# A change to a kernel

A Trainium2 kernel in raw Bass. Each change is traced through the code before it is run; then its result is given, and at the end why.

## The inputs

From the reference program:

~~~python
D_MODEL = 1024
BATCH = 1
SEQ = 512
DEPTH = 1
CONV_WIDTH = D_MODEL
CONV_K = 3
HEAD_DIM = 64
N_Q_HEADS = 8
N_KV_HEADS = 2
GQA_GROUP = N_Q_HEADS // N_KV_HEADS
WINDOW = 128
BLOCK = WINDOW
ROPE_THETA = 10000.0
Q_WIDTH = N_Q_HEADS * HEAD_DIM
KV_WIDTH = N_KV_HEADS * HEAD_DIM
D_FF = 2816
FFN_CONV_K = 3
EPS = 1e-5
IN_SIZES = (CONV_WIDTH, CONV_WIDTH, CONV_WIDTH, Q_WIDTH, KV_WIDTH, KV_WIDTH, D_MODEL, D_MODEL)
IN_WIDTH = sum(IN_SIZES)
IN_SPLITS = tuple(int(c) for c in np.cumsum(IN_SIZES)[:-1])
N_SB_HEADS = 8
N_FOX_HEADS = 8
SB_WIDTH = N_SB_HEADS * HEAD_DIM
FOX_WIDTH = N_FOX_HEADS * HEAD_DIM
MIX_WIDTH = SB_WIDTH + FOX_WIDTH
IN_WIDTH_2 = 3 * SB_WIDTH + 3 * FOX_WIDTH + N_FOX_HEADS
BLOCK_Q = 128
N_MOD = 9
EPS_2 = 1e-6
_drawn_inputs = setup_inputs
def setup_inputs(seed=0):
    out = dict(first_inputs(seed))
    for name, value in second_inputs(seed + 1).items():
        if name != "x":
            out[name + "_2"] = value
    return out
def setup_inputs(seed=0):
    import zlib
    import numpy as np
    out = dict(_drawn_inputs(seed))
    spreads = {}
    factors = {'b_attn_out': 4.341,
     'sinks': 5.548,
     'norm_ffn_w': 3.777,
     'ffn_conv_b': 5.4,
     'b_mod_2': 3.639,
     'g_ffn1_2': 6.342,
     'g_mix_2': 4.565,
     'g_q_2': 8.0,
     'g_k_2': 8.0,
     'g_ffn2_2': 7.942}
    for name, (base, spread) in spreads.items():
        noise = np.random.default_rng([zlib.crc32(name.encode()), seed]).standard_normal(out[name].shape)
        drawn = base * np.exp(spread * noise) if base else spread * noise
        out[name] = jnp.asarray(drawn.astype(out[name].dtype))
    for name, factor in factors.items():
        out[name] = (out[name] * factor).astype(out[name].dtype)
    return out
~~~

## The kernel

This version passes the check below. Parts that the changes do not touch are left out, as marked.

~~~python
from contextlib import ExitStack
import numpy as np
import concourse.bass as bass
from concourse import mybir
from concourse.alu_op_type import AluOpType as ALU
ACT = mybir.ActivationFunctionType
F32 = mybir.dt.float32
F32R = mybir.dt.float32r
I32 = mybir.dt.int32
AX_X = mybir.AxisListType.X
P = 128
SEQ = 512
TB = SEQ // P
D_MODEL = 1024
KC = D_MODEL // P
HEAD_DIM = 64
# ... lines 17 to 19 left out
N_SWA_HEADS = 8
IN1 = dict(cb=0, cc=1024, cx=2048, q=3072, k=3584, v=3712, gc=3840, ga=4864)
IN2 = dict(sq=0, sk=512, sv=1024, fq=1536, fk=2048, fv=2560, ff=3072)
N_FOX = 8
N_MOD = 9
# ... lines 25 to 28 left out
EPS1 = 1e-5
EPS2 = 1e-6
# ... lines 31 to 37 left out
SLOTS = 4
LN_EXP = "natural_log_exp_and_others"
# ... lines 40 to 44 left out
PACKED = ((0, 0, 512), (1, 512, 384), (2, 896, 384))
ATT_BANKS = ((2, 3, 4), (5, 6, 7))
N_STEPS = 8
N_SB = 4
HEAD_ORDER = (0, 1, 2, 3, 6, 4, 5, 7)
OPEN_STRIPS = 3
AUX = 7
# ... lines 52 to 61 stand in the diff
    _r = _t * P
    for _name, _n in _tile:
        VEC[_name] = _r
# ... lines 65 to 72 stand in the diff
    U[name] = len(UNITS)
    UNITS.extend(strips)
stage_units("qkv", [("w_in", IN1["q"] + c * P, 0, KC) for c in range(6)])
stage_units("conv", [("w_in", IN1[s] + t * P, 0, KC) for t in range(KC) for s in ("cc", "cx", "cb", "gc")])
# ... lines 77 to 87 left out
stage_units("gate_f", [("w_in_2", IN2["ff"] + N_FOX - P, 0, KC)])
stage_units("proj", [("w_in_2", IN2[s] + t * P, 0, KC) for names in (("sq", "sk", "sv"), ("fq", "fk", "fv")) for t in range(4) for s in names])
stage_units("w_o", [("w_o_2", t * P, 0, KC) for t in range(KC)])
# ... lines 91 to 97 stand in the diff
        Y_FILL[_f, _p] = 16 + _f * FF_TILES + sum(FF_PARTS[:_p])
def constants():
    c = np.zeros((P, N_CONST), np.float32)
    p, f = np.arange(P)[:, None], np.arange(P)[None, :]
    half = HEAD_DIM // 2
    c[:, C_IDENT:C_IDENT + P] = p == f
    c[:, C_ROT:C_ROT + P] = np.where(f % HEAD_DIM < half, -1.0 * (p == f + half), 1.0 * (p == f - half))
# ... lines 105 to 119 left out
def f32(t):
    return t.bitcast(F32)
def two_blocks(nc, d, out):
    ctx = ExitStack()
    with ctx:
        def sb(name, shape, dt=F32, stack=ctx):
            return stack.enter_context(nc.sbuf_tensor(name, shape, dt))
        def sem(name):
            return ctx.enter_context(nc.semaphore(name))
        w_hi = [sb(f"w_hi{n}", [P, KC, P], F32R) for n in range(SLOTS)]
        with ExitStack() as r0:
            w_raw = [sb(f"w_raw{n}", [P, KC, P], F32, r0) for n in range(SLOTS)]
        with ExitStack() as r0:
            w_lo = [sb(f"w_lo{n}", [P, KC, P], F32R, r0) for n in range(SLOTS)]
            ctx.push(r0.pop_all())
        x = sb("x", [P, KC, SEQ])
        vec = sb("vec", [P, 3 * P])
        consts = sb("consts", [P, N_CONST])
        ident = consts[:, C_IDENT:C_IDENT + P]
        ident_r = sb("ident_r", [P, P], F32R)
        ones = sb("ones", [P, P])
# ... lines 141 to 143 left out
        ones_neg = sb("ones_neg", [P, P], F32R)
        ones_r = sb("ones_r", [P, P], F32R)
        small = sb("small", [P, 40])
        sink_c = sb("sink_c", [P, N_SWA_HEADS])
        bf_c = sb("bf_c", [P, N_FOX])
        mod = sb("mod", [P, MOD_TILES])
        gains = sb("gains", [P, 6 * KC])
        c_act = sb("c_act", [P, KC])
        ssum = sb("ssum", [P, SEQ])
        rstd = sb("rstd", [P, SEQ])
        t_a = [sb(f"t_a{n}", [P, SEQ + 2]) for n in range(2)]
        t_b = [sb(f"t_b{n}", [P, SEQ]) for n in range(2)]
        sb("align", [P, 112])
        u_hi = sb("u_hi", [P, KC, SEQ], F32R)
        u_lo = sb("u_lo", [P, KC, SEQ], F32R)
        with ExitStack() as r1:
            heads = sb("heads", [P, 6, SEQ], F32, r1)
            fq, fk, nf = (sb(n, [P, SEQ], F32, r1) for n in ("fq", "fk", "nf"))
# ... lines 162 to 167 stand in the diff
        with ExitStack() as r2:
            x_in = sb("x_in", [P, TB, D_MODEL], F32, r2)
            vec_rows = sb("vec_rows", [P, 3, P], F32, r2)
        with ExitStack() as r2:
            mod_raw = [sb(f"mod_raw{n}", [P, D_MODEL], F32, r2) for n in range(MOD_RING)]
        with ExitStack() as r2:
# ... lines 174 to 188 left out
        with ExitStack() as r3:
# ... lines 190 to 196 left out
            with ExitStack() as r4:
# ... lines 198 to 200 left out
            ctx.push(r3.pop_all())
        ps = ctx.enter_context(nc.psum_tensor("ps", [P, 8, SEQ], F32))
        att = (att_a, att_b)
# ... lines 204 to 212 stand in the diff
        squared, summed, total_done, rstd_set = (sem(n) for n in ("squared", "summed", "total_done", "rstd_set"))
        normed, u_hi_set, u_lo_set, x_updated = (sem(n) for n in ("normed", "u_hi_set", "u_lo_set", "x_updated"))
        hidden_set, y_hi_set, y_lo_set, hidden_act = (sem(n) for n in ("hidden_set", "y_hi_set", "y_lo_set", "hidden_act"))
        hidden_pre = sem("hidden_pre")
        rotated, roped, v_turned, v_set, k_copied, kv_set = (
            sem(n) for n in ("rotated", "roped", "v_turned", "v_set", "k_copied", "kv_set"))
        q_hi_set, q_lo_set, v_hi_set, v_lo_set = (sem(n) for n in ("q_hi_set", "q_lo_set", "v_hi_set", "v_lo_set"))
        w_scored, w_peak, w_exped, w_prob, w_turned, w_valued, w_out = (
            sem(n) for n in ("w_scored", "w_peak", "w_exped", "w_prob", "w_turned", "w_valued", "w_out"))
        p_hi_set, p_lo_set = sem("p_hi_set"), sem("p_lo_set")
        o_hi_set, o_lo_set, gated, g_set, ga_set, at_set = (
            sem(n) for n in ("o_hi_set", "o_lo_set", "gated", "g_set", "ga_set", "at_set"))
        mod_in = [sem(f"mod_in{n}") for n in range(MOD_RING)]
        mod_taken, mod_turned, mod_set = sem("mod_taken"), sem("mod_turned"), sem("mod_set")
        f_set, f_turned, f_sum, f_log, f_exp, fc_summed, fc_set, fc_turned, nf_set, aux_set = (
            sem(n) for n in ("f_set", "f_turned", "f_sum", "f_log", "f_exp", "fc_summed", "fc_set", "fc_turned", "nf_set", "aux_set"))
        proj_v, pv_turned = sem("proj_v"), sem("pv_turned")
# ... lines 230 to 237 left out
        def bank(b):
            return ps[:, b, :]
        def ubank(u):
            return ps[:, 3 if u == U["w_o"] + 2 else u % 2, :]
# ... lines 242 to 249 left out
        EPS_COL = {EPS1: small[:, 0:1], EPS2: small[:, 1:2]}
        v_t = t_a[0][:, 2:2 + SEQ]
        pos32 = t_a[0][:, 2:2 + SEQ]
        ang, rnd, cos_t, sin_t = att_a[:, 0:SEQ], att_a[:, SEQ:2 * SEQ], att_b[:, 0:SEQ], att_b[:, SEQ:2 * SEQ]
        w_mod = d["w_mod_2"][0]
        out_tok = out[0].rearrange("(t p) n -> p t n", p=P)
        GAIN = {"mix": lambda c: vcol("norm_mix_w", c), "ffn0": lambda c: vcol("norm_ffn_w", c)}
        SHIFT = {"mix": None, "ffn0": None}
        for _s, _name in enumerate(("ffn1", "mix2", "ffn2")):
# ... lines 259 to 277 stand in the diff
                    if m < MOD_RING:
                        e.wait_ge(hidden_set, KC)
                    else:
                        e.wait_ge(mod_taken, m - MOD_RING + 1)
                    e.dma_start(mod_raw[m % MOD_RING][:, :], w_mod[k * P:(k + 1) * P, s0:s0 + D_MODEL]).then_inc(mod_in[m % MOD_RING], 16)
        def scalar(e):
            own = [0]
            def after_own(ins):
                ins.then_inc(act_own, 1)
                own[0] += 1
                e.wait_ge(act_own, own[0])
            cut = [0]
            def cut_hi(u):
                if u >= N_UNITS or u < cut[0]:
                    return
                assert u == cut[0]
                cut[0] += 1
                n_k = UNITS[u][3]
                e.wait_ge(raw_in[u % SLOTS], 16 * (u // SLOTS + 1))
                e.activation(w_hi[u % SLOTS][:, 0:n_k, :], w_raw[u % SLOTS][:, 0:n_k, :], ACT.Copy).then_inc(hi_cut, 1)
            def squares(which, ready):
                n0 = SQ[which] * KC
                for c in range(KC):
                    ready(c)
                    if n0 + c >= 2:
                        e.wait_ge(summed, n0 + c - 1)
                    e.activation(t_b[c % 2][:, :], x[:, c, :], ACT.Square).then_inc(squared, 1)
            def root(which):
                e.preload_act_table_set(LN_EXP)
                e.wait_ge(total_done, SQ[which] + 1)
                after_own(e.activation(rstd[:, :], bank(AUX), ACT.Ln, bias=EPS_COL[EPS_OF[which]], scale=1.0 / D_MODEL))
                e.activation(rstd[:, :], rstd[:, :], ACT.Exp, scale=-0.5).then_inc(rstd_set, 1)
            def norm(which, first_unit):
                cut_hi(first_unit + 2)
                root(which)
# ... lines 313 to 319 stand in the diff
                                 bias=SHIFT[which](c) if SHIFT[which] else 0.0).then_inc(u_hi_set, 1)
            def residual(u0, which=None):
                for c in range(KC):
                    u = u0 + c
                    cut_hi(u + 2)
                    if which:
                        e.wait_ge(bank_read[u % 2], u // 2 + 1)
# ... lines 327 to 367 stand in the diff
                e.wait_ge(k_copied, 2)
                e.activation(k1[:, kv, :], bank(2 + kv), ACT.Copy).then_inc(kv_set, 1)
            def stage_heads(n, q_src, k_src, v_src):
                for h in range(2):
                    rows = slice(HEAD_DIM * h, HEAD_DIM * (h + 1))
                    e.activation(q_hi[rows, h, :], q_src[rows, :], ACT.Copy, scale=SCALE).then_inc(q_hi_set, 1)
                e.activation(k_hi[:, 0, :], k_src, ACT.Copy).then_inc(q_hi_set, 1)
                if v_src is not None:
                    stage_values(v_src)
            def stage_values(v_src):
                for h in range(2):
                    cols = slice(HEAD_DIM * h, HEAD_DIM * (h + 1))
                    e.activation(v_hi[:, :, h, cols], v_src(h), ACT.Copy).then_inc(v_hi_set, 1)
            def win_exp(n, head):
                nm, den, es = small[:, 8:12], small[:, 12:16], small[:, 16:20]
                e.wait_ge(w_peak, n + 1)
                for b in range(TB):
                    reg = ps[:, 2 + b // 2, (b % 2) * W_N:(b % 2 + 1) * W_N]
                    e.activation(att_a[:, b * W_N:(b + 1) * W_N], reg, ACT.Exp, bias=nm[:, b:b + 1], accum_out=den[:, b:b + 1])
                e.activation(es, nm, ACT.Exp, bias=sink_c[:, head:head + 1]).then_inc(w_exped, 1)
            def win_cut(n):
                e.wait_ge(w_turned, n + 1)
                for b, at, w in ((4, 0, 512), (5, 512, 384)):
                    e.activation(w_p_hi[:, at:at + w], ps[:, b, 0:w], ACT.Copy).then_inc(p_hi_set, 1)
            e.wait_ge(row_landed, 32)
            for r in range(4):
                for j in range(2):
                    t = 2 * r + j
                    for s, sec in enumerate(("cc", "cx", "cb", "gc")):
                        step = 4 * j + s
                        u = U["conv"] + 4 * t + s
# ... lines 399 to 409 left out
                        if step == 5:
                            e.wait_ge(w_valued, 2 * r + 2)
                            e.activation(q1[:, r, :], bank(O_BANK), ACT.Copy).then_inc(w_out, 1)
# ... lines 413 to 478 left out
            def stage_q(q_src, n0):
                for h in range(2):
                    rows = slice(HEAD_DIM * h, HEAD_DIM * (h + 1))
# ... lines 482 to 484 left out
            def stage_k_each(k_src):
                for h in range(2):
                    rows = slice(HEAD_DIM * h, HEAD_DIM * (h + 1))
# ... lines 488 to 512 left out
            def fox_exp(i, n):
# ... lines 514 to 516 left out
                for b in range(TB):
                    j = TB - 1 - b
                    ins = e.activation(att[n][:, TRI_OFF[j]:TRI_OFF[j] + TRI_N[j]], tri(slot_banks(i, n), j), ACT.Exp,
                                       bias=nm[:, b:b + 1], accum_out=den[:, b:b + 1])
# ... lines 521 to 648 left out
        def vector(e):
            own = [0]
            def after_own(ins):
                ins.then_inc(dve_own, 1)
                own[0] += 1
                e.wait_ge(dve_own, own[0])
            cut = [0]
            def cut_lo(u):
                if u >= N_UNITS or u < cut[0]:
                    return
                assert u == cut[0]
                cut[0] += 1
                n_k = UNITS[u][3]
                e.wait_ge(hi_cut, u + 1)
                e.tensor_tensor(w_lo[u % SLOTS][:, 0:n_k, :], w_raw[u % SLOTS][:, 0:n_k, :], f32(w_hi[u % SLOTS][:, 0:n_k, :]), ALU.subtract).then_inc(lo_cut, 1)
            def add_square(which, c):
                n = SQ[which] * KC + c
                e.wait_ge(squared, n + 1)
                if c == 0:
                    if SQ[which]:
                        e.wait_ge(total_done, SQ[which])
                    e.tensor_copy(ssum[:, :], t_b[0][:, :]).then_inc(summed, 1)
                else:
                    e.wait_ge(summed, n)
# ... lines 673 to 679 stand in the diff
                    if SHIFT[which] is None:
                        e.tensor_tensor(u_lo[:, c, :], t_b[c % 2][:, :], f32(u_hi[:, c, :]), ALU.subtract).then_inc(u_lo_set, 1)
                    else:
                        e.scalar_tensor_tensor(out=u_lo[:, c, :], in0=t_b[c % 2][:, :], scalar=SHIFT[which](c), in1=f32(u_hi[:, c, :]),
                                               op0=ALU.add, op1=ALU.subtract).then_inc(u_lo_set, 1)
                cut_lo(first_unit + 2)
                e.wait_ge(rstd_set, SQ[which] + 1)
                e.wait_ge(summed, SQ[which] * KC + KC)
                for c in range(KC):
                    if c >= 2:
                        low(c - 2)
                        e.wait_ge(u_lo_set, f * KC + c - 1)
                    e.scalar_tensor_tensor(out=t_b[c % 2][:, :], in0=x[:, c, :], scalar=GAIN[which](c), in1=rstd[:, :],
                                           op0=ALU.mult, op1=ALU.mult).then_inc(normed, 1)
                low(KC - 2)
                low(KC - 1)
# ... lines 696 to 708 left out
            def mod_chunk(m):
# ... lines 710 to 714 left out
                if k == 0:
                    e.tensor_scalar(acc, r, c_act[:, 0:1], None, ALU.mult).then_inc(mod_taken, 1)
                else:
                    e.wait_ge(mod_taken, m)
                    e.scalar_tensor_tensor(out=acc, in0=r, scalar=c_act[:, k:k + 1], in1=acc, op0=ALU.mult, op1=ALU.add).then_inc(mod_taken, 1)
            def conv(dst, src, w_col, last_sem, bias=None):
                if bias is None:
                    after_own(e.tensor_scalar(dst, src[:, 2:2 + SEQ], w_col(2), None, ALU.mult))
                else:
# ... lines 724 to 748 stand in the diff
            for table, turn, add in ((sin_t, 0.0, 0.0), (cos_t, 0.25, TWO_PI / 4)):
                after_own(e.tensor_scalar(rnd, ang, 1.0 / TWO_PI, turn, ALU.mult, ALU.add))
                after_own(e.tensor_scalar(rnd, rnd, ROUND, None, ALU.add))
                after_own(e.tensor_scalar(rnd, rnd, ROUND, None, ALU.subtract))
                after_own(e.scalar_tensor_tensor(out=table, in0=rnd, scalar=-PI_A, in1=ang, op0=ALU.mult, op1=ALU.add))
                after_own(e.scalar_tensor_tensor(out=table, in0=rnd, scalar=-PI_B, in1=table, op0=ALU.mult, op1=ALU.add))
                if add:
                    after_own(e.tensor_scalar(table, table, add, None, ALU.add))
                e.tensor_scalar(table, table, 3.141592, -3.141592, ALU.min, ALU.max).then_inc(angle_set, 1)
            def rope(c):
                dst = q1[:, c, :] if c < 4 else k1[:, 0, :]
                e.wait_ge(rotated, c + 1)
                e.wait_ge(tables_set, 2)
# ... lines 762 to 769 left out
            def stage_heads(n, q_src, k_src, v_src):
                for h in range(2):
                    rows = slice(HEAD_DIM * h, HEAD_DIM * (h + 1))
# ... lines 773 to 784 left out
            def win_peak(n, head):
# ... lines 786 to 789 left out
                e.tensor_scalar(nm, mx, sink_c[:, head:head + 1], -1.0, ALU.max, ALU.mult).then_inc(w_peak, 1)
            def win_divide(n):
# ... lines 792 to 794 left out
                after_own(e.reciprocal(den, den))
                for b in range(TB):
                    w = att_a[:, b * W_N:(b + 1) * W_N]
                    ins = e.tensor_scalar(w, w, den[:, b:b + 1], None, ALU.mult)
                ins.then_inc(w_prob, 1)
            def cut_banks(pieces, n0):
                for i, (b, at, w) in enumerate(pieces):
                    e.wait_ge(p_hi_set, n0 + i + 1)
                    e.tensor_tensor(w_p_lo[:, at:at + w], ps[:, b, 0:w], f32(w_p_hi[:, at:at + w]), ALU.subtract).then_inc(p_lo_set, 1)
            e.wait_ge(row_landed, 32)
            for r in range(4):
                for j in range(2):
                    t = 2 * r + j
                    for s, sec in enumerate(("cc", "cx", "cb", "gc")):
                        step = 4 * j + s
                        u = U["conv"] + 4 * t + s
# ... lines 811 to 822 left out
                        if sec == "cx":
                            e.wait_ge(unit_done, u + 1)
                            e.wait_ge(bank_read[(u - 1) % 2], (u - 1) // 2 + 1)
                            e.scalar_tensor_tensor(out=t_a[j][:, 2:2 + SEQ], in0=ubank(u), scalar=vcol("b_in", IN1["cx"] // P + t), in1=y,
                                                   op0=ALU.add, op1=ALU.mult).then_inc(bank_read[u % 2], 1)
# ... lines 828 to 832 left out
                            e.scalar_tensor_tensor(out=y, in0=ubank(u), scalar=vcol("b_in", IN1["cb"] // P + t), in1=y,
                                                   op0=ALU.add, op1=ALU.mult).then_inc(bank_read[u % 2], 1)
# ... lines 835 to 839 left out
            for c in range(KC):
                u = U["conv_out"] + c
                cut_lo(u + 2)
                e.wait_ge(unit_done, u + 1)
                e.wait_ge(bank_read[(U["conv"] + 31) % 2], (U["conv"] + 31) // 2 + 1)
                e.tensor_tensor(g_conv[:, c, :], g_conv[:, c, :], ubank(u), ALU.mult).then_inc(bank_read[u % 2], 1)
            for t in range(KC):
# ... lines 847 to 849 left out
                cut_lo(u + 3)
                e.wait_ge(unit_done, u + 2)
                e.wait_ge(bank_read[u % 2], u // 2 + 1)
                e.scalar_tensor_tensor(out=t_a[j][:, 2:2 + SEQ], in0=ubank(u + 1), scalar=vcol("b_attn_out", t), in1=t_b[j][:, :],
                                       op0=ALU.add, op1=ALU.mult).then_inc(bank_read[(u + 1) % 2], 1)
                e.wait_ge(bank_read[(u + 1) % 2], (u + 1) // 2 + 1)
                e.tensor_tensor(t_b[j][:, :], t_a[j][:, 2:2 + SEQ], g_conv[:, t, :], ALU.add).then_inc(hidden_set, 1)
# ... lines 857 to 862 stand in the diff
                    u0 = U[f, "up", part]
                    y0 = Y_FILL[f, part]
                    for t in range(tiles):
# ... lines 866 to 868 left out
                        cut_lo(u + 2)
# ... lines 870 to 873 left out
                        e.wait_ge(unit_done, u + 2)
# ... lines 875 to 878 left out
                        e.tensor_tensor(t_b[j][:, :], t_b[j][:, :], ubank(u + 1), ALU.mult).then_inc(bank_read[(u + 1) % 2], 1)
# ... lines 880 to 893 left out
                after_own(e.tensor_tensor(mod[:, t0:t1], ps[:, b, t0:t1], vec[:, VEC["b_mod_2"] + t0:VEC["b_mod_2"] + t1], ALU.add))
# ... lines 895 to 904 left out
                    e.scalar_tensor_tensor(out=x[:, c, :], in0=x[:, c, :], scalar=vcol("norm_final_w", c), in1=rstd[:, :],
                                           op0=ALU.mult, op1=ALU.mult).then_inc(x_updated, 1)
# ... lines 907 to 922 left out
            def stage_q(q_src, n0):
                e.wait_ge(st_q_hi, n0 + 2)
                for h in range(2):
                    rows = slice(HEAD_DIM * h, HEAD_DIM * (h + 1))
# ... lines 927 to 932 left out
            def stage_k_each(k_src, n0):
                for h in range(2):
                    rows = slice(HEAD_DIM * h, HEAD_DIM * (h + 1))
# ... lines 936 to 949 left out
            def sb_cut(n, ready, n0):
                first = own[0]
                for k in range(4):
                    if k < 3:
                        _, at, w = PACKED[k]
# ... lines 955 to 957 left out
                    if k:
                        _, at, w = PACKED[k - 1]
# ... lines 960 to 993 left out
            def stage_normed(i):
                n0 = staged(i - 1)
# ... lines 996 to 1038 left out
            for i in range(N_SB, N_STEPS):
# ... lines 1040 to 1059 left out
                if i + 2 == N_STEPS:
                    for pos in range(4):
                        fill_head(pos)
                    e.wait_ge(u_hi_set, FILL["heads"] * KC + 5)
                    e.tensor_tensor(u_lo[:, i, :], bank(slot_banks(i, 0)[0]), f32(u_hi[:, i, :]), ALU.subtract).then_inc(u_lo_set, 1)
                stage_v(i + 1)
                if i + 2 == N_STEPS:
                    for pos in range(5, 7):
                        fill_head(pos)
            residual(U["w_o"], lambda c: factor(1, c), "ffn2")
            norm("ffn2", U[2, "up", 0])
# ... lines 1071 to 1082 stand in the diff
            e.memset(f_wide[:, :, :], 0.0).then_inc(pool_set, 1)
            for t in (k_hi, k_lo):
                e.memset(f32(t[:, 1, :]), 0.0).then_inc(pool_set, 1)
# ... lines 1086 to 1095 left out
            e.wait_ge(pool_set, 9 + 7)
# ... lines 1097 to 1109 left out
            for c in range(KC):
                src = out_sb[:, c, :]
# ... lines 1112 to 1114 left out
        def tensor(e):
            def mm(out_, lhsT, rhs, start, stop=True, skip=False):
                return e.matmul(out_, lhsT, rhs, start=start, stop=stop, skip_group_check=skip)
            def turn(out_, in_, n=P):
                return e.transpose(out_, in_, consts[0:n, C_IDENT:C_IDENT + n])
            def three(out_, left, right, start, stop, skip=False):
                mm(out_, left[0], right[0], start, skip, skip=skip and not start)
                mm(out_, left[0], right[1], False, skip, skip=skip)
                return mm(out_, left[1], right[0], False, stop or skip, skip=skip)
# ... lines 1124 to 1134 left out
            def keep_busy(n, b=2):
                for _ in range(n):
                    mm(ps[:, b, 0:2 * P], ones_r[:, :], mask_win[:, :], True, True)
            def unit_pair(u, acts, ready):
                for v in (u, u + 1):
                    e.wait_ge(lo_cut, v + 1)
                    if v >= 2:
                        e.wait_ge(bank_read[v % 2], v // 2)
                for k in range(KC):
                    e.wait_ge(ready[0], ready[1] + k + 1)
                    for v in (u, u + 1):
                        c = v % SLOTS
                        ins = three(ubank(v), (w_hi[c][:, k, :], w_lo[c][:, k, :]), (acts[0][:, k, :], acts[1][:, k, :]), k == 0, k == KC - 1)
                        if k == KC - 1:
                            ins.then_inc(unit_done, 1)
            u_act, y_act, o_act = (u_hi, u_lo), (y_hi, y_lo), (o_hi, o_lo)
# ... lines 1151 to 1189 stand in the diff
            for tb in range(TB):
# ... lines 1191 to 1196 stand in the diff
                e.wait_ge(q_lo_set, 3 * r + 3)
                if n:
                    e.wait_ge(w_exped, n)
                else:
                    e.wait_ge(kv_set, 2)
                for b in range(TB):
                    reg = ps[:, 2 + b // 2, (b % 2) * W_N:(b % 2 + 1) * W_N]
# ... lines 1204 to 1209 left out
            def win_turn(n):
# ... lines 1211 to 1213 left out
                for j in range(TB):
                    for b in range(j, min(j + 2, TB)):
                        src = att_a[:, b * W_N + (0 if b > j else P):b * W_N + (P if b > j else W_N)]
# ... lines 1217 to 1219 left out
            def win_values(n, r, h):
# ... lines 1221 to 1224 left out
                for j in range(TB):
                    w = min(2, TB - j) * P
                    at = j * W_N
                    ins = three(ps[:, O_BANK, j * P:j * P + w], (v_hi[:, j, h, :], v_lo[:, j, h, :]), (w_p_hi[:, at:at + w], w_p_lo[:, at:at + w]),
                                h == 0 and j == 0, True, skip=True)
                ins.then_inc(w_valued, 1)
            e.wait_ge(const_set, 1)
            e.wait_ge(v_set, 1)
            e.wait_ge(rstd_set, 1)
            for r in range(4):
                for step in range(8):
                    if step in (1, 3):
                        if step == 3:
                            win_values(2 * r, r, 0)
                        win_scores(2 * r + step // 2, r, step // 2)
# ... lines 1240 to 1453 left out
~~~

## The check

Each version is built for the chip and then run in the instruction-level simulator with its race detector on. The run must end, and the outputs must be finite and agree with the reference within bounds. A version can fail by a data race, a semaphore race, a deadlock, NaN or inf, wrong values, a read of memory that it has not written, or a refusal by the build. The simulator fills memory that was never written with NaN and refuses most reads of bytes that still belong to an earlier tile. The race detector takes semaphore waits and drains, with what follows from them, as order. Queue order serves between TensorE's matmuls and transposes, except in the row-tile case below; on another engine it does not order a compute instruction's write after an earlier compute instruction's read, whatever the distance. It also counts as data races, when nothing orders them, two engines on one PSUM bank and 32-partition quadrant, reads included; two matmuls from different row tiles of one tiling mode into one bank and quadrant; and two Pool instructions in which different Q7 cores both read or both write the same 16 partitions, the cores being counted from each operand's start partition. A wait on an engine's compute instruction covers its earlier compute instructions. Most reads of SBUF or PSUM bytes last written under another tensor's name are refused, padding included.

## Change 1, to the kernel above

~~~diff
--- before.py
+++ after.py
@@ -52,10 +52,9 @@
 O_BANK = 7
 W_N = 2 * P
 VEC_TILES = (
-    (("norm_mix_w", 8), ("b_in", 46), ("conv_mix_w", 24), ("b_attn_out", 8), ("norm_ffn_w", 8),
-     ("norm_final_w", 8), ("g_ffn1_2", 8), ("g_mix_2", 8), ("g_ffn2_2", 8)),
+    (("norm_mix_w", 8), ("b_in", 46), ("conv_mix_w", 24)),
     (("ffn_conv_w", 3 * FF_TILES), ("ffn_conv_b", FF_TILES), ("g_q_2", 4), ("g_k_2", 4), ("c_2", 8)),
-    (("b_mod_2", N_MOD * KC),),
+    (("b_mod_2", N_MOD * KC), ("b_attn_out", 8), ("norm_ffn_w", 8), ("norm_final_w", 8), ("g_ffn1_2", 8), ("g_mix_2", 8), ("g_ffn2_2", 8)),
 )
 VEC = {}
 for _t, _tile in enumerate(VEC_TILES):
@@ -65,8 +64,11 @@
         _r += _n
 VEC_ROWS = [sum(n for _, n in tile) for tile in VEC_TILES]
 N_VEC = sum(len(tile) for tile in VEC_TILES)
-C_IDENT, C_ROT, C_DUP, C_TRIU, C_TRIN, C_HEADS, C_LE, C_GT, C_FREQ = 0, 128, 256, 512, 640, 768, 896, 1024, 1152
-N_CONST = C_FREQ + 1
+C_IDENT, C_FREQ, C_ROT, C_DUP, C_TRIU, C_TRIN, C_HEADS, C_LE, C_GT = 0, 128, 192, 320, 576, 704, 832, 960, 1088
+N_FIRST = C_FREQ + 1
+N_CONST = C_GT + P
+HALF = SEQ // 2
+TURN_BANKS = 5
 UNITS = []
 U = {}
 def stage_units(name, strips):
@@ -91,7 +93,7 @@
 ffn_units(2, "w2_gate_2", 0, "w2_up_2", 0, "w2_down_2")
 N_UNITS = len(UNITS)
 FILL = {"mix": 0, "ffn0": 1, "ffn1": 2, "mix2": 3, "heads": 4, "ffn2": 5}
-SQ = {"mix": 0, "ffn0": 1, "final": 2, "ffn1": 3, "mix2": 4, "ffn2": 5}
+SQ = {"ffn0": 0, "final": 1, "ffn1": 2, "mix2": 3, "ffn2": 4}
 Y_FILL = {"conv": 0, "merge": 8}
 for _f in range(3):
     for _p in range(3):
@@ -162,6 +164,8 @@
             f_wide = sb("f_wide", [P, TB, P], F32, r1)
             gate = sb("gate", [P, 3 * TB * N_FOX], F32, r1)
         with ExitStack() as r1:
+            x_norm = sb("x_norm", [P, TB, D_MODEL], F32, r1)
+        with ExitStack() as r1:
             y_hi = sb("y_hi", [P, KC, SEQ], F32R, r1)
             y_lo = sb("y_lo", [P, KC, SEQ], F32R, r1)
             ctx.push(r1.pop_all())
@@ -204,9 +208,12 @@
         raw_in = [sem(f"raw_in{n}") for n in range(SLOTS)]
         hi_cut, lo_cut, unit_done = sem("hi_cut"), sem("lo_cut"), sem("unit_done")
         bank_read = [sem(f"bank_read{n}") for n in range(2)]
-        const_in, x_landed, vec_landed, pos_landed, row_landed = (
-            sem(n) for n in ("const_in", "x_landed", "vec_landed", "pos_landed", "row_landed"))
+        first_in, const_in, pos_landed, row_landed = (sem(n) for n in ("first_in", "const_in", "pos_landed", "row_landed"))
+        x_landed = [sem(f"x_landed{tb}") for tb in range(TB)]
+        vec_landed = [sem(f"vec_landed{t}") for t in range(len(VEC_TILES))]
         x_turned, x_set, vec_turned, vec_set = (sem(n) for n in ("x_turned", "x_set", "vec_turned", "vec_set"))
+        warm_set, row_root, row_scaled, half_turned, half_hi, half_lo = (
+            sem(n) for n in ("warm_set", "row_root", "row_scaled", "half_turned", "half_hi", "half_lo"))
         pool_set, const_set, tables_set = sem("pool_set"), sem("const_set"), sem("tables_set")
         angle_set, silu_c_set = sem("angle_set"), sem("silu_c_set")
         act_own, dve_own, pe_own = sem("act_own"), sem("dve_own"), sem("pe_own")
@@ -259,19 +266,45 @@
             GAIN[_name] = lambda c, s=_s: gains[:, s * KC + c:s * KC + c + 1]
             SHIFT[_name] = lambda c, s=_s: mod[:, 3 * s * KC + c:3 * s * KC + c + 1]
         EPS_OF = {"mix": EPS1, "ffn0": EPS1, "final": EPS1, "ffn1": EPS2, "mix2": EPS2, "ffn2": EPS2}
+        ssq, row_r = small[:, 32:36], small[:, 36:40]
+        def half(h):
+            return slice(h * HALF, (h + 1) * HALF)
+        def half_bank(h, c):
+            return ps[:, 2 + (h * KC + c) % TURN_BANKS, 0:HALF]
         def factor(s, c):
             return gains[:, (3 + s) * KC + c:(3 + s) * KC + c + 1]
         MOD_CUTS = (0, 36, 48, 60, MOD_TILES)
         MOD_BANK = (6, 5, 4, 4)
+        def load_vec(e, t):
+            for name, n in VEC_TILES[t]:
+                r = VEC[name] - t * P
+                src = d[name]
+                axes = "abcd"[:len(src.shape)]
+                flat = src.rearrange(" ".join(axes) + " -> (" + " ".join(axes) + ")") if len(axes) > 1 else src
+                e.dma_start(vec_rows[r:r + n, t, :], flat.rearrange("(r p) -> r p", p=P)).then_inc(vec_landed[t], 16)
         def sync(e):
-            e.dma_start(consts[:, :], d["consts"]).then_inc(const_in, 16)
             x_tok = d["x"][0].rearrange("(t p) n -> p t n", p=P)
-            for tb in range(TB):
-                e.dma_start(x_in[:, tb, :], x_tok[:, tb, :]).then_inc(x_landed, 16)
-            for u in range(N_UNITS):
-                if u >= SLOTS:
-                    e.wait_ge(unit_done, u - SLOTS + 1)
+            def load_x(tb):
+                e.dma_start(x_in[:, tb, :], x_tok[:, tb, :]).then_inc(x_landed[tb], 16)
+            def load_strip(u):
                 e.dma_start(w_raw[u % SLOTS][:, 0:UNITS[u][3], :], strip(u)).then_inc(raw_in[u % SLOTS], 16)
+            e.dma_start(consts[:, 0:N_FIRST], d["consts"][:, 0:N_FIRST]).then_inc(first_in, 16)
+            load_x(0)
+            load_x(1)
+            load_strip(0)
+            load_x(2)
+            load_strip(1)
+            load_x(3)
+            e.dma_start(consts[:, C_ROT:N_CONST], d["consts"][:, C_ROT:N_CONST]).then_inc(const_in, 16)
+            load_strip(2)
+            load_strip(3)
+            for t in range(1, len(VEC_TILES)):
+                load_vec(e, t)
+            e.dma_start(sink_c[:, :], d["sinks"].broadcast_to([P, N_SWA_HEADS])).then_inc(row_landed, 16)
+            e.dma_start(bf_c[:, :], d["b_f_2"].broadcast_to([P, N_FOX])).then_inc(row_landed, 16)
+            for u in range(SLOTS, N_UNITS):
+                e.wait_ge(unit_done, u - SLOTS + 1)
+                load_strip(u)
                 m = u - U["mix_out"] - MOD_LAG
                 if 0 <= m < MOD_CHUNKS:
                     k, s0 = m % KC, (m // KC) * D_MODEL
@@ -313,7 +346,7 @@
                 if first_unit:
                     e.wait_ge(unit_done, first_unit)
                 f = FILL[which]
-                n0 = [FILL[n] for n in ("mix", "ffn0", "ffn1", "mix2", "ffn2")].index(f) * KC
+                n0 = [FILL[n] for n in ("ffn0", "ffn1", "mix2", "ffn2")].index(f) * KC
                 for c in range(KC):
                     e.wait_ge(normed, n0 + c + 1)
                     e.activation(u_hi[:, c, :], t_b[c % 2][:, :], ACT.Identity,
@@ -327,41 +360,56 @@
                         if c >= 2:
                             e.wait_ge(summed, SQ[which] * KC + c - 1)
                         e.activation(t_b[c % 2][:, :], x[:, c, :], ACT.Square).then_inc(squared, 1)
-            for t, tile in enumerate(VEC_TILES):
-                for name, n in tile:
-                    r = VEC[name] - t * P
-                    src = d[name]
-                    axes = "abcd"[:len(src.shape)]
-                    flat = src.rearrange(" ".join(axes) + " -> (" + " ".join(axes) + ")") if len(axes) > 1 else src
-                    e.dma_start(vec_rows[r:r + n, t, :], flat.rearrange("(r p) -> r p", p=P)).then_inc(vec_landed, 16)
+            load_vec(e, 0)
             e.dma_start(pos32.bitcast(I32), d["positions"].broadcast_to([P, SEQ])).then_inc(pos_landed, 16)
-            e.dma_start(sink_c[:, :], d["sinks"].broadcast_to([P, N_SWA_HEADS])).then_inc(row_landed, 16)
-            e.dma_start(bf_c[:, :], d["b_f_2"].broadcast_to([P, N_FOX])).then_inc(row_landed, 16)
+            def row_norm(tb):
+                if tb == 0:
+                    e.wait_ge(pool_set, 2)
+                e.wait_ge(x_landed[tb], 16)
+                after_own(e.activation(x_norm[:, tb, :], x_in[:, tb, :], ACT.Square, accum_out=ssq[:, tb:tb + 1]))
+                after_own(e.activation(row_r[:, tb:tb + 1], ssq[:, tb:tb + 1], ACT.Ln, bias=EPS_COL[EPS1], scale=1.0 / D_MODEL))
+                e.activation(row_r[:, tb:tb + 1], row_r[:, tb:tb + 1], ACT.Exp, scale=-0.5).then_inc(row_root, 1)
+            def first_hi(h, c):
+                if (h, c) == (0, 0):
+                    e.wait_ge(vec_set, 1)
+                e.wait_ge(half_turned, h * KC + c + 1)
+                e.activation(u_hi[:, c, half(h)], half_bank(h, c), ACT.Copy, scale=GAIN["mix"](c)).then_inc(half_hi if h == 0 else u_hi_set, 1)
+            e.preload_act_table_set(LN_EXP)
+            row_norm(0)
+            row_norm(1)
+            cut_hi(0)
+            for c in range(5):
+                first_hi(0, c)
+            row_norm(2)
+            for c in range(5, KC):
+                first_hi(0, c)
+            cut_hi(1)
+            row_norm(3)
             for c in range(KC):
-                e.wait_ge(x_turned, c + 1)
-                e.activation(x[:, c, :], bank(2 + c % 4), ACT.Copy).then_inc(x_set, 1)
-            squares("mix", lambda c: e.wait_ge(x_set, c + 1))
+                first_hi(1, c)
+            cut_hi(2)
+            cut_hi(3)
             e.wait_ge(vec_set, 3)
             e.activation(c_act[:, :], vec[:, VEC["c_2"]:VEC["c_2"] + KC], ACT.Silu).then_inc(silu_c_set, 1)
-            cut_hi(0)
-            cut_hi(1)
-            e.wait_ge(pool_set, 3 + 4 + 2)
-            norm("mix", 0)
-            for n in range(2):
-                e.wait_ge(angle_set, n + 1)
-                table = (sin_t, cos_t)[n]
-                e.activation(table, table, ACT.Sin).then_inc(tables_set, 1)
             for c in range(6):
                 u = U["qkv"] + c
                 cut_hi(u + 2)
                 e.wait_ge(unit_done, u + 1)
                 if c == 0:
-                    e.wait_ge(vec_turned, 3)
-                    e.wait_ge(x_turned, KC)
+                    e.wait_ge(vec_turned, len(VEC_TILES))
+                if c == 1:
+                    for n in range(2):
+                        e.wait_ge(angle_set, n + 1)
+                        table = (sin_t, cos_t)[n]
+                        e.activation(table, table, ACT.Sin).then_inc(tables_set, 1)
                 dst = q1[:, c, :] if c < 4 else (k1[:, 0, :] if c == 4 else v_t)
                 if c == 5:
                     e.wait_ge(angle_set, 2)
                 e.activation(dst, ubank(u), ACT.Identity, bias=vcol("b_in", IN1["q"] // P + c)).then_inc(bank_read[u % 2], 1)
+                if c < 4:
+                    for v in (2 * c, 2 * c + 1):
+                        e.wait_ge(x_turned, v + 1)
+                        e.activation(x[:, v, :], bank(2 + v % 2), ACT.Copy).then_inc(x_set, 1)
             e.wait_ge(v_turned, 1)
             e.activation(v1[:, :, :], bank(6).rearrange("p (t n) -> p t n", n=P), ACT.Copy).then_inc(v_set, 1)
             for kv in range(2):
@@ -673,7 +721,7 @@
                     e.tensor_tensor(ssum[:, :], ssum[:, :], t_b[c % 2][:, :], ALU.add).then_inc(summed, 1)
             def norm(which, first_unit):
                 f = FILL[which]
-                order = [FILL[n] for n in ("mix", "ffn0", "ffn1", "mix2", "ffn2")].index(f)
+                order = [FILL[n] for n in ("ffn0", "ffn1", "mix2", "ffn2")].index(f)
                 n0 = order * KC
                 def low(c):
                     e.wait_ge(u_hi_set, f * KC + c + 1)
@@ -724,25 +772,46 @@
                     after_own(e.tensor_scalar(dst, src[:, 2:2 + SEQ], w_col(2), bias, ALU.mult, ALU.add))
                 after_own(e.scalar_tensor_tensor(out=dst, in0=src[:, 1:1 + SEQ], scalar=w_col(1), in1=dst, op0=ALU.mult, op1=ALU.add))
                 e.scalar_tensor_tensor(out=dst, in0=src[:, 0:SEQ], scalar=w_col(0), in1=dst, op0=ALU.mult, op1=ALU.add).then_inc(last_sem, 1)
+            e.wait_ge(pool_set, 1)
+            e.tensor_copy(ones_r[:, :], ones[:, :]).then_inc(warm_set, 1)
+            e.wait_ge(vec_turned, 1)
+            e.tensor_copy(vec[:, 0:VEC_ROWS[0]], ps[:, 7, 0:VEC_ROWS[0]]).then_inc(vec_set, 1)
+            def scale_row(tb):
+                e.wait_ge(row_root, tb + 1)
+                e.tensor_scalar(x_norm[:, tb, :], x_in[:, tb, :], row_r[:, tb:tb + 1], None, ALU.mult).then_inc(row_scaled, 1)
+            def first_lo(h, c):
+                e.wait_ge(half_hi if h == 0 else u_hi_set, c + 1)
+                e.scalar_tensor_tensor(out=u_lo[:, c, half(h)], in0=half_bank(h, c), scalar=GAIN["mix"](c), in1=f32(u_hi[:, c, half(h)]),
+                                       op0=ALU.mult, op1=ALU.subtract).then_inc(half_lo if h == 0 else u_lo_set, 1)
+            scale_row(0)
+            scale_row(1)
+            e.wait_ge(vec_set, 1)
+            cut_lo(0)
+            for c in range(5):
+                first_lo(0, c)
+            scale_row(2)
+            for c in range(5, KC):
+                first_lo(0, c)
+            cut_lo(1)
+            scale_row(3)
+            for c in range(KC):
+                first_lo(1, c)
+            cut_lo(2)
+            for t in range(1, len(VEC_TILES)):
+                rows = VEC_ROWS[t]
+                e.wait_ge(vec_turned, t + 1)
+                e.tensor_copy(vec[:, t * P:t * P + rows], ps[:, 7, t * P:t * P + rows]).then_inc(vec_set, 1)
+            cut_lo(3)
             e.wait_ge(const_in, 16)
-            e.wait_ge(pool_set, 3)
+            e.wait_ge(pool_set, 5)
             e.tensor_copy(ident_r[:, :], ident)
             e.tensor_copy(mask_win[:, 0:P], consts[:, C_LE:C_LE + P])
             e.tensor_copy(mask_win[:, P:2 * P], consts[:, C_GT:C_GT + P])
             e.tensor_scalar(mask_first[:, 0:P], ones[:, :], MASKED, None, ALU.mult)
             e.tensor_copy(mask_first[:, P:2 * P], consts[:, C_GT:C_GT + P])
             e.tensor_copy(tri_neg[:, :], consts[:, C_TRIN:C_TRIN + P])
-            e.tensor_scalar(ones_neg[:, :], ones[:, :], -1.0, None, ALU.mult)
-            e.tensor_copy(ones_r[:, :], ones[:, :]).then_inc(const_set, 1)
-            e.wait_ge(vec_turned, 3)
-            for t, rows in enumerate(VEC_ROWS):
-                e.tensor_copy(vec[:, t * P:t * P + rows], ps[:, 6, t * P:t * P + rows]).then_inc(vec_set, 1)
-            for c in range(KC):
-                add_square("mix", c)
-            cut_lo(0)
-            cut_lo(1)
-            e.wait_ge(vec_set, 3)
-            norm("mix", 0)
+            e.tensor_scalar(ones_neg[:, :], ones[:, :], -1.0, None, ALU.mult).then_inc(const_set, 1)
+            e.wait_ge(first_in, 16)
             e.wait_ge(pos_landed, 16)
             after_own(e.tensor_copy(ang, pos32.bitcast(I32)))
             after_own(e.tensor_scalar(ang, ang, consts[:, C_FREQ:C_FREQ + 1], None, ALU.mult))
@@ -857,6 +926,7 @@
                 e.wait_ge(y_hi_set, Y_FILL["merge"] + t + 1)
                 e.tensor_tensor(y_lo[:, t, :], t_b[j][:, :], f32(y_hi[:, t, :]), ALU.subtract).then_inc(y_lo_set, 1)
             e.wait_ge(silu_c_set, 1)
+            e.wait_ge(x_set, KC)
             residual(U["mix_out"], None, "ffn0")
             def ffn(f, gain=None, last=None, final=False):
                 for part, tiles in enumerate(FF_PARTS):
@@ -1071,12 +1141,12 @@
             ffn(2, lambda c: factor(2, c))
         def gpsimd(e):
             e.memset(ones[:, :], 1.0).then_inc(pool_set, 1)
+            e.memset(small[:, 0:1], EPS1).then_inc(pool_set, 1)
+            e.memset(small[:, 1:2], EPS2).then_inc(pool_set, 1)
             e.memset(t_a[0][:, 0:2], 0.0).then_inc(pool_set, 1)
             e.memset(t_a[1][:, 0:2], 0.0).then_inc(pool_set, 1)
             for t in (q_hi, q_lo, v_hi, v_lo):
                 e.memset(f32(t[:]), 0.0).then_inc(pool_set, 1)
-            e.memset(small[:, 0:1], EPS1).then_inc(pool_set, 1)
-            e.memset(small[:, 1:2], EPS2).then_inc(pool_set, 1)
             e.wait_ge(mod_turned, 4)
             for t in (q_hi, q_lo, v_hi, v_lo):
                 e.memset(f32(t[:]), 0.0).then_inc(pool_set, 1)
@@ -1151,39 +1221,80 @@
             def total(which):
                 e.wait_ge(summed, (SQ[which] + 1) * KC)
                 mm(bank(AUX), ones[:, :], ssum[:, :], True, True).then_inc(total_done, 1)
-            e.wait_ge(const_in, 16)
-            e.wait_ge(x_landed, 16 * TB)
-            for c in range(KC):
-                b = 2 + c % 4
-                if c >= 4:
-                    e.wait_ge(x_set, c - 3)
-                for tb in range(TB):
-                    ins = turn(ps[:, b, tb * P:(tb + 1) * P], x_in[:, tb, c * P:(c + 1) * P])
-                ins.then_inc(x_turned, 1)
-            e.wait_ge(vec_landed, 16 * N_VEC)
-            for t, rows in enumerate(VEC_ROWS):
-                turn(ps[:, 6, t * P:t * P + rows], vec_rows[0:rows, t, :], rows).then_inc(vec_turned, 1)
-            e.wait_ge(pool_set, 1)
-            e.wait_ge(const_set, 1)
-            e.wait_ge(x_set, KC)
-            keep_busy(40)
-            total("mix")
-            keep_busy(40)
+            def warm_up(n):
+                for _ in range(n):
+                    mm(ps[:, 0, 0:P], ones_r[:, :], ones_r[:, :], True, True)
+            def turn_half(tb, c):
+                n = tb // 2 * KC + c
+                if n >= TURN_BANKS:
+                    v = n - TURN_BANKS + 1
+                    if v <= KC:
+                        e.wait_ge(half_lo, v)
+                    else:
+                        e.wait_ge(u_lo_set, v - KC)
+                ins = turn(half_bank(tb // 2, c)[:, tb % 2 * P:(tb % 2 + 1) * P], x_norm[:, tb, c * P:(c + 1) * P])
+                if tb % 2:
+                    ins.then_inc(half_turned, 1)
+            def half_strip(u, h, k):
+                if k == 0 and h == 0:
+                    e.wait_ge(lo_cut, u + 1)
+                e.wait_ge(half_lo if h == 0 else u_lo_set, k + 1)
+                ins = three(ubank(u)[:, half(h)], (w_hi[u][:, k, :], w_lo[u][:, k, :]), (u_hi[:, k, half(h)], u_lo[:, k, half(h)]), k == 0, k == KC - 1)
+                if k == KC - 1 and h == 1:
+                    ins.then_inc(unit_done, 1)
+            e.wait_ge(warm_set, 1)
+            warm_up(20)
+            e.wait_ge(first_in, 16)
+            e.wait_ge(vec_landed[0], 16 * len(VEC_TILES[0]))
+            turn(ps[:, 7, 0:VEC_ROWS[0]], vec_rows[0:VEC_ROWS[0], 0, :], VEC_ROWS[0]).then_inc(vec_turned, 1)
+            for tb in range(2):
+                e.wait_ge(row_scaled, tb + 1)
+                for c in range(TURN_BANKS):
+                    turn_half(tb, c)
+                warm_up(8)
+            for k in range(KC):
+                half_strip(0, 0, k)
+                if TURN_BANKS + k < KC:
+                    turn_half(0, TURN_BANKS + k)
+                    turn_half(1, TURN_BANKS + k)
+            for k in range(KC):
+                half_strip(1, 0, k)
+                if k in (1, 5):
+                    tb = 2 + k // 5
+                    e.wait_ge(row_scaled, tb + 1)
+                    for c in range(TURN_BANKS):
+                        turn_half(tb, c)
+            for k in range(KC):
+                half_strip(0, 1, k)
+                if TURN_BANKS + k < KC:
+                    turn_half(2, TURN_BANKS + k)
+                    turn_half(3, TURN_BANKS + k)
+            for t in range(1, len(VEC_TILES)):
+                e.wait_ge(vec_landed[t], 16 * len(VEC_TILES[t]))
+                e.wait_ge(vec_set, 1)
+                rows = VEC_ROWS[t]
+                turn(ps[:, 7, t * P:t * P + rows], vec_rows[0:rows, t, :], rows).then_inc(vec_turned, 1)
+            for k in range(KC):
+                half_strip(1, 1, k)
             def rotate(c):
                 dst = q1[:, c, :] if c < 4 else k1[:, 0, :]
                 u = U["qkv"] + c
                 e.wait_ge(bank_read[u % 2], u // 2 + 1)
-                if c < 2:
-                    e.wait_ge(x_set, KC)
-                else:
+                if c == 0:
+                    e.wait_ge(const_in, 16)
+                if c >= 2:
                     e.wait_ge(roped, c - 1)
                 mm(bank(4 + c % 2), consts[:, C_ROT:C_ROT + P], dst, True, True).then_inc(rotated, 1)
-            unit_pair(U["qkv"], u_act, (u_lo_set, FILL["mix"] * KC))
             for c in range(1, 6):
                 if c > 1:
                     unit(U["qkv"] + c, u_act)
-                if c:
-                    rotate(c - 1)
+                rotate(c - 1)
+                if c < 5:
+                    for v in (2 * c - 2, 2 * c - 1):
+                        e.wait_ge(x_set, max(v - 1, 0))
+                        for tb in range(TB):
+                            ins = turn(ps[:, 2 + v % 2, tb * P:(tb + 1) * P], x_in[:, tb, v * P:(v + 1) * P])
+                        ins.then_inc(x_turned, 1)
             u = U["qkv"] + 5
             e.wait_ge(bank_read[u % 2], u // 2 + 1)
             e.wait_ge(vec_set, 3)
@@ -1191,6 +1302,7 @@
                 ins = turn(ps[:, 6, tb * P:(tb + 1) * P], v_t[:, tb * P:(tb + 1) * P])
             ins.then_inc(v_turned, 1)
             e.wait_ge(roped, 5)
+            e.wait_ge(x_set, KC)
             for kv in range(2):
                 mm(bank(2 + kv), consts[:, C_DUP + kv * P:C_DUP + (kv + 1) * P], k1[:, 0, :], True, True).then_inc(k_copied, 1)
             def win_scores(n, r, h):
~~~

### Trace

1. Hunks in order.
- `VEC_TILES` regrouped: 78, tile 1 unchanged, 72+48=120 rows; 3, 5, 7 DMAs.
- Constants reordered; `N_FIRST`=129, `C_ROT`=192, `N_CONST`=1216, `HALF`=256, `TURN_BANKS`=5.
- `SQ` drops "mix".
- `x_norm` [P,4,1024] in a scoped `r1`, over the bytes of `heads` and of `y_hi`.
- New semaphores: `first_in`, per-block `x_landed`, per-tile `vec_landed`, `warm_set`, `row_root`, `row_scaled`, `half_turned`, `half_hi`, `half_lo`.
- `ssq`, `row_r` in `small[:, 32:40]`; `half_bank` cycles banks 2..6; `sync` reordered.
- ScalarE: `n0` list shortened; `row_norm`, `first_hi`; Sin moved to c==1; `x` copies from banks 2, 3.
- VectorE: `order` shortened; `scale_row`, `first_lo`; `vec` copied from bank 7; `x_set` wait before `residual`.
- GpSimd: EPS memsets second and third.
- TensorE: `warm_up`, `turn_half`, `half_strip`, `x` transposes in the qkv loop; `x_set` wait before the `C_DUP` matmuls.

2. Constants and space. The two DMAs cover columns 0:129 and 192:1216; `C_GT`+128=1216. The gap 129:192 has no constant in it. `ident` and `C_FREQ` arrive under `first_in`, waited by TensorE and VectorE; `rotate(0)` waits `const_in`. `x_norm` is 16 KiB, below the 32 KiB of `y_hi`+`y_lo`; `consts` grows by 252 bytes. Small growth.

3. `row_norm`. `pool_set` 2 covers the `EPS1` memset, now second. Square, Ln, Exp are chained by `after_own`. Square's junk in `x_norm[:, tb]` is overwritten by `scale_row` after `row_root` tb+1. TensorE reads it after `row_scaled` tb+1. In the later `turn_half(0/1, 5+k)` and `turn_half(2/3, 5+k)` those waits have already passed. Chain closed.

4. Bank rotation, n = h*8+c, bank 2+n%5. n=5 reuses bank 2 after `half_lo` 1, which is `first_lo(0,0)`, itself after `half_hi` 1. n=8 (bank 5, last held by n=3) waits `half_lo` 4. n=12 (bank 4, n=7) waits `half_lo` 8. n=13: v=9, `u_lo_set` 1, reader of n=8. n=15: `u_lo_set` 3, reader of n=10, bank 2. ScalarE and VectorE reads of one bank are ordered by `half_hi`/`u_hi_set`. tb=2 writes columns 0:128 and tb=3 columns 128:256 before `half_turned` rises, so both are written before the read.

5. Deadlock test. TensorE at `half_strip(0,0,0)` needs `lo_cut` 1 and `half_lo` 1; `cut_hi(0)` needs only `raw_in`, `first_hi(0,0)` needs `half_turned` 1, already issued. `half_strip(0,0,5)` needs `first_hi(0,5)`, which follows `row_norm(2)` (DMA only) and `half_turned` 6, issued at k=0. In strip 1, k=1: `row_scaled` 3 and `half_lo` up to 8 come before `cut_lo(1)`/`scale_row(3)`. k=5: `row_scaled` 4 needs `row_norm(3)`, after `cut_hi(1)`. `half_strip(0,1,k)` needs `half_turned` 9+k; 14..16 are issued at k=0..2. VectorE's `vec_turned` 2 wait follows `first_lo(1,7)`, and TensorE issues those turns after `half_strip(0,1,7)`. No cycle so far.

6. Counts. `u_hi_set` and `u_lo_set` each gain 8 from h=1, as `norm("mix")` gave, so `FILL` holds. `normed`, `squared`, `summed`, `total_done`, `rstd_set` lose the "mix" round, and `SQ` and the lists shift by one. `half_hi` and `half_lo` each have one incrementing engine.

7. Bank 7 and `vec`. Is a transpose into bank 7 concurrent with a VectorE read? Turn t=0 increments `vec_turned` to 1; VectorE copies, `vec_set` 1. In the loop, t=1 waits `vec_landed[1]` 80 and `e.wait_ge(vec_set, 1)`, then writes `ps[:, 7, 128:...]`, `vec_turned` 2. t=2 waits `vec_landed[2]` 112 and again `vec_set` 1 only, then writes `ps[:, 7, 256:376]` on all 128 partitions. VectorE at t=1 waits `vec_turned` 2 and reads `ps[:, 7, 128:128+rows]`. That copy is ordered after turn 1 but has no order with turn 2: VectorE does not wait for 3, and TensorE does not wait for `vec_set` 2. The old code waited `vec_turned` 3 before any copy. The Trainium skill, "PSUM — Partial Sum Buffer", states that two engines on one bank and quadrant collide even at disjoint columns, and the check counts this as a race. Nothing between the two closes it: a PSUM bank conflict on bank 7, unordered on every schedule.

8. Accumulation in banks 0 and 1. `warm_up(8)` ends before `half_strip(0,0,0)` starts with `start=True`. The h=0 group of unit 0 completes before the h=1 group starts; a `first_mm` clears bits, not data, so columns 0:256 survive. Transposes in between go to banks 2..7. ScalarE reads after `unit_done`. Values intact.

9. Removed waits and the one left behind. Unchanged TensorE code has `e.wait_ge(rstd_set, 1)` before the `for r in range(4)` attention and conv loop. The first increment came from `root("mix")`, called by the removed `norm("mix", 0)`. `row_norm` increments `row_root`, not `rstd_set`. The first `rstd_set` increment is now `root("ffn0")`, which waits `total_done` 1; `total("ffn0")` is a TensorE instruction after the conv, conv_out and mix_out units, behind that very wait. TensorE never passes it: a certain deadlock, by the printed lines. It is met after the qkv stage, later than step 7.

10. The `x` transposes. v=0 and 1 overwrite banks 2, 3, last read by `first_lo(1,7)` and `first_lo(1,3)`, covered by `u_lo_set` 8 in `half_strip`. v≥2 waits `x_set` v-1, the copy from the same bank. ScalarE at c copies v=2c, 2c+1, issued by TensorE at trip c+1 after `rotate(c)`, which waits `bank_read` from the Identity just before those copies. `rotate(0)` into bank 4 follows `first_lo(1,4)` by the same `u_lo_set` wait. `x_set` 8 precedes the `C_DUP` matmuls. Consistent.

11. Moved Sin. `angle_set` comes from VectorE after `cut_lo(3)`, which needs `cut_hi(3)`, issued early; `cut_hi(3)` needs only `raw_in[3]`. ScalarE's `vec_set` 3 is met before. The `v_t` write over `pos32` follows `unit_done` and `angle_set` 2. Where `att_a`, `q1` and `x_in` lie relative to each other is in lines left out.

12. Weighing. Two faults stand in the printed lines. The bank 7 conflict between turn t=2 and the VectorE copy of tile 1 has no ordering on any schedule, and both instructions execute before unit 1 completes. The stale `rstd_set` wait hangs TensorE, but only after the six qkv units. The race is met first; the deadlock would be reported instead only if the race were raised at the end of a run or the build found the cycle. The forecast is a data race on PSUM bank 7.

Verdict before the run: it fails with a data race (chance of passing: 2 in 100).

### Result

The version failed with a data race.

~~~text
PsumBankConflict: PSUM bank conflict (core 0): DVE READ(ps) and the earlier PE WRITE(ps) both use PSUM bank 7, partitions 0-31, and nothing orders them: the earlier instruction is PE instruction #143 and engine DVE is only synchronized with PE instructions through #142.
Prior Instruction I-5792 :  PE Matmult wait:S[vec_set]>=1 out=[dt.float32@ps_set+3840:[[4096, 128], [1, 120]]] in=[dt.float32@consts_set:[[1216, 120], [1, 120]], dt.float32@vec_rows_set+256:[[384, 120], [1, 128]]] start_tensor_calc=True stop_tensor_calc=True is_transpose=True tile_size=(128, 128) tile_position=(0, 0)  update:S[vec_turned]++1
Current Instruction I-2777 : DVE TensorCopy wait:S[vec_turned]>=2 out=[dt.float32@vec_set+128:[[384, 128], [1, 104]]] in=[dt.float32@ps_set+3712:[[4096, 128], [1, 104]]]  update:S[vec_set]++1
~~~

## Trying a fix

Step 7 found it: PE #143 is turn t=2 (120 columns), released by `vec_set` 1, and DVE's 104-column copy of tile 1 waits only `vec_turned` 2. Turn t must wait `vec_set` t. The patch also mends step 9's stale wait and the dropped `pool_set` 9 wait.

~~~diff
--- before.py
+++ after.py
@@ -391,4 +391,5 @@
             cut_hi(3)
             e.wait_ge(vec_set, 3)
+            e.wait_ge(pool_set, 9)
             e.activation(c_act[:, :], vec[:, VEC["c_2"]:VEC["c_2"] + KC], ACT.Silu).then_inc(silu_c_set, 1)
             for c in range(6):
@@ -1272,5 +1273,5 @@
             for t in range(1, len(VEC_TILES)):
                 e.wait_ge(vec_landed[t], 16 * len(VEC_TILES[t]))
-                e.wait_ge(vec_set, 1)
+                e.wait_ge(vec_set, t)
                 rows = VEC_ROWS[t]
                 turn(ps[:, 7, t * P:t * P + rows], vec_rows[0:rows, t, :], rows).then_inc(vec_turned, 1)
@@ -1343,5 +1344,4 @@
             e.wait_ge(const_set, 1)
             e.wait_ge(v_set, 1)
-            e.wait_ge(rstd_set, 1)
             for r in range(4):
                 for step in range(8):
~~~

Turn 2 now follows the copy of tile 1, which needs only turn 1, so no cycle arises. Bank 7 is free for `win_values` through the earlier `vec_set` 3 wait. ScalarE again follows the nine Pool memsets, which wait for nothing, before it writes `q_hi` and `v_hi`. The main risk is in left-out lines: absolute counts of the shortened norm semaphores, and whether `q1` or `att_a` shares bytes with `x_in`, now read later. Chance of passing: 70 in 100.

The patched version passed the check.

The pass confirms the three hunks together; the patched version was not run on a chip. `e.wait_ge(vec_set, t)` cures the bank 7 fault; it gives up the possible overlap of the copy of tile 1 with turn 2 and the TensorE instructions behind it. Neither the `rstd_set` deletion nor the `pool_set` wait was tested alone. In the printed lines VectorE has no `pool_set` 9 wait of its own, so its order after the memsets likely comes from left-out lines.

## Why change 1 failed

Two engines on one PSUM bank and quadrant collide even at disjoint columns: the check applies this rule, and the Trainium skill, "PSUM — Partial Sum Buffer", states it. Before the change, `e.wait_ge(vec_turned, 3)` came before any copy.

By that page a chip is harmed when the two overlap in time: `PSUM_COLLISION`, status 1004, and mostly wrong data for the reader (not run on a chip).

The trace in hindsight. Step 7 decided it, naming the pair, the bank and both waits as the message does.

Step 12 is false in "both instructions execute before unit 1 completes": only the transpose must. `half_strip(1, 1, k)` does not wait for the copy; one printed bound is TensorE's later `e.wait_ge(vec_set, 3)`, still ahead of the `rstd_set` wait, so the ranking holds. The result settles the doubt there: the race was reported before any hang. The hang itself was not run.

Step 9 rested on left-out lines for the place of `total("ffn0")`, and it never examines ScalarE's removed `e.wait_ge(pool_set, 3 + 4 + 2)`. That wait covered the GpSimd memsets of `q_hi`, `q_lo`, `v_hi` and `v_lo`; outside GpSimd, the printed waits of the failing version reach only `pool_set` 5. Step 12's count of two faults leaves this out. The patched version restores the wait on ScalarE. Step 11 left the placement of `att_a`, `q1` and `x_in` to left-out lines; the patched version passed without a change to it.

To carry over. When a single wait for all TensorE writes into a PSUM bank is split into per-piece waits, check each reader against the later writes into the same bank and quadrant, since disjoint columns do not separate them.
